# A change to a kernel

A Trainium2 kernel in Tile for eight cores. Each change is traced through the code before it is run; then its result is given, and at the end why.

## The inputs

From the reference program:

~~~python
D_MODEL = 1024
BATCH = 1
SEQ = 1024
DEPTH = 1
D_MIX = D_MODEL
DIFF_WIDTH = D_MIX // 2
DIFF_HEADS = 4
DIFF_QK_DIM = 64
DIFF_V_DIM = DIFF_WIDTH // DIFF_HEADS
NSA_WIDTH = D_MIX - DIFF_WIDTH
NSA_HEADS = 8
NSA_HEAD_DIM = NSA_WIDTH // NSA_HEADS
NSA_KV_HEADS = 2
NSA_GROUP = NSA_HEADS // NSA_KV_HEADS
CMP_BLOCK = 32
CMP_STRIDE = 16
CMP_HIDDEN = 256
SEL_BLOCK = 64
SEL_TOPK = 8
N_LOCAL_BLOCKS = 2
FORCE_BONUS = 1000.0
WINDOW = 512
Q_BLOCK = 128
SEL_Q_BLOCK = 32
RMS_EPS = 1e-6
NEG_BIG = -1e30
COL_DIFF_Q = DIFF_HEADS * 2 * DIFF_QK_DIM
COL_DIFF_K = DIFF_HEADS * 2 * DIFF_QK_DIM
COL_DIFF_V = DIFF_WIDTH
COL_DIFF_Z = DIFF_WIDTH
COL_NSA_Q = NSA_WIDTH
COL_NSA_KV = 6 * NSA_KV_HEADS * NSA_HEAD_DIM
COL_NSA_Z = NSA_WIDTH
COL_NSA_GATE = 3 * NSA_HEADS
IN_COLS = COL_DIFF_Q + COL_DIFF_K + COL_DIFF_V + COL_DIFF_Z + COL_NSA_Q + COL_NSA_KV + COL_NSA_Z + COL_NSA_GATE
kernel_name = 'hymba_diffattn_nsa_block'
_drawn_inputs = setup_float32
def setup_float32(seed: int = 0) -> dict:
    key = jax.random.key(0)
    ks = jax.random.split(key, 20)
    f32 = jnp.float32
    nrm = lambda k, shape, s: jax.random.normal(k, shape, f32) * s
    return {
        'x': nrm(ks[0], (BATCH, SEQ, D_MODEL), 1.0),
        'norm_g': 1.0 + nrm(ks[1], (DEPTH, D_MODEL), 0.02),
        'w_in': nrm(ks[2], (DEPTH, D_MODEL, IN_COLS), D_MODEL ** -0.5),
        'diff_q_norm_g': 1.0 + nrm(ks[3], (DEPTH, DIFF_QK_DIM), 0.02),
        'diff_k_norm_g': 1.0 + nrm(ks[4], (DEPTH, DIFF_QK_DIM), 0.02),
        'diff_lambda_q1': nrm(ks[5], (DEPTH, DIFF_QK_DIM), 0.1),
        'diff_lambda_k1': nrm(ks[6], (DEPTH, DIFF_QK_DIM), 0.1),
        'diff_lambda_q2': nrm(ks[7], (DEPTH, DIFF_QK_DIM), 0.1),
        'diff_lambda_k2': nrm(ks[8], (DEPTH, DIFF_QK_DIM), 0.1),
        'diff_subln_g': 1.0 + nrm(ks[9], (DEPTH, DIFF_V_DIM), 0.02),
        'nsa_q_norm_g': 1.0 + nrm(ks[10], (DEPTH, NSA_HEAD_DIM), 0.02),
        'nsa_k_norm_g': 1.0 + nrm(ks[11], (DEPTH, 3, NSA_HEAD_DIM), 0.02),
        'cmp_pos': nrm(ks[12], (DEPTH, 2, CMP_BLOCK, NSA_HEAD_DIM), 0.1),
        'cmp_w1': nrm(ks[13], (DEPTH, 2, CMP_BLOCK * NSA_HEAD_DIM, CMP_HIDDEN), (CMP_BLOCK * NSA_HEAD_DIM) ** -0.5),
        'cmp_b1': nrm(ks[14], (DEPTH, 2, CMP_HIDDEN), 0.01),
        'cmp_w2': nrm(ks[15], (DEPTH, 2, CMP_HIDDEN, NSA_HEAD_DIM), CMP_HIDDEN ** -0.5),
        'w_out': nrm(ks[16], (DEPTH, D_MIX, D_MODEL), D_MIX ** -0.5),
    }
def setup_float32(seed=0):
    import zlib
    import numpy as np
    out = dict(_drawn_inputs(seed))
    spreads = {}
    factors = {'norm_g': 3.926,
     'diff_q_norm_g': 7.458,
     'diff_k_norm_g': 8.0,
     'diff_lambda_q1': 200.0,
     'diff_lambda_q2': 2.972,
     'diff_lambda_k2': 4.558,
     'diff_subln_g': 23.568,
     'nsa_q_norm_g': 8.0,
     'nsa_k_norm_g': 8.0,
     'cmp_pos': 5.695,
     'cmp_b1': 36.641}
    for name, (base, spread) in spreads.items():
        noise = np.random.default_rng([zlib.crc32(name.encode()), seed]).standard_normal(out[name].shape)
        drawn = base * np.exp(spread * noise) if base else spread * noise
        out[name] = __import__('jax').numpy.asarray(drawn.astype(out[name].dtype))
    for name, factor in factors.items():
        out[name] = (out[name] * factor).astype(out[name].dtype)
    return out
def setup_inputs():
    return {k: jnp.asarray(v).astype(jnp.bfloat16) for k, v in setup_float32(0).items()}
~~~

## The kernel

This version passes the check below. Parts that the changes do not touch are left out, as marked.

~~~python
import collections
import itertools
from contextlib import ExitStack
import numpy as np
import concourse.bass as bass
import concourse.tile as tile
from concourse import mybir
from concourse.kernels.custom_comms.operand import DstId, remote_transfer
from concourse.libnrt import PhysicalAddress, logical_to_physical_core_id
from concourse.replica_groups import get_dma_mask_from_physical
F16, BF16, F32 = mybir.dt.float16, mybir.dt.bfloat16, mybir.dt.float32
ACT = mybir.ActivationFunctionType
OP = mybir.AluOpType
AX = mybir.AxisListType
EPS = 1e-6
BIG = 32768.0
KA = 128
C_DQ, C_DK, C_DV, C_KSW, C_KCV, C_VSW, C_NQ, C_NZ, C_NG, C_DZ, C_END = (
    0, 256, 512, 768, 896, 1024, 1152, 1408, 1664, 1688, 1944)
T_ID, T_BIG, T_BD, T_C4, T_W4, T_CMP, T_END = 0, 128, 256, 384, 512, 640, 1144
M_W, M_C, M_D, M_END = 0, 128, 640, 1152
NEG = -1e30
def input_shard_spec():
    return {}
def _rows(b0, b1):
    while b0 < b1:
        n = min(b1 - b0, {0: 4, 1: 1, 2: 2, 3: 1}[b0 % 4])
        yield b0, b0 + n
        b0 += n
def _peer(arm, r):
    phys = logical_to_physical_core_id(arm.logical - arm.logical % 8 + r, arm.node_id_4)
    return PhysicalAddress.from_phys(phys, node_id=arm.node_id_4)
def _tables():
# ... lines 34 to 44 left out
    for j in range(4):
# ... lines 46 to 49 left out
        s16[j, :, T_C4:T_C4 + 128] = np.tile(neg(posn[:, None] <= qpos[None, :]), (1, 4))
        s16[j, :, T_W4:T_W4 + 128] = np.tile(neg(posn[:, None] > qpos[None, :]), (1, 4))
        late = np.where(posn[None, :] <= qpos[:, None], 0.0, NEG)
        msk[j, :, M_W:M_W + 128] = np.tile(np.where(posn[None, :] > qpos[:, None], 0.0, NEG), (4, 1))
        msk[j, :, M_C + 384:M_C + 512] = np.tile(late, (4, 1))
# ... lines 55 to 60 left out
        f32[j, :, 0:32] = np.tile(np.eye(32), (4, 1))
        cs, ss = 16 * np.arange(63)[:, None], 64 * np.arange(16)[None, :]
        f32[j, :63, 32:48] = (cs < ss + 64) & (cs + 32 > ss)
        for T in range(2):
# ... lines 65 to 71 left out
        f32[j, :, 112] = np.tile(qpos >= 31, 4)
# ... lines 73 to 82 left out
def kernel(tc, ins, outs):
# ... lines 84 to 93 left out
    MM = nc.tensor.matmul
    nc.scalar.preload_act_table_set("natural_log_exp_and_others")
    groups = [list(range(8))]
    with tc.sbuf_pool(name="cst", bufs=1) as cst, tc.sbuf_pool(name="wk", bufs=2) as wk, \
            ExitStack() as stk:
        ps = None
        def T(shape, dt, name):
            return cst.tile(shape, dt, name=name)
        def one_ps(dt=F32, name="one"):
            return ps.tile([128, 512 if dt == F32 else 1024], dt, name=name, tag="one")
        def sm_ps(dt=F32, name="sm"):
            return ps.tile([128, 512 if dt == F32 else 1024], dt, name=name, tag="one")
        def acc_ps(name="acc"):
            return ps.tile([128, 512], F32, name=name, tag="acc", bufs=3)
# ... lines 108 to 111 left out
        wt = cst.tile([128, 8, C_END], BF16, name="wt", tag="w")
        c16 = T([128, T_END], F16, "c16")
        c32 = T([128, 120], F32, "c32")
        cm16 = T([128, M_END], BF16, "cm16")
# ... lines 116 to 121 left out
        for Th in range(2):
# ... lines 123 to 128 left out
        ld(pr2[5:9, :], ins["cmp_b1"][0].rearrange("v (h p) -> (v h) p", p=128))
        def wload(dst, n, off):
            sp(wt[:, :, dst:dst + n], w_in[:, :, bass.ds(off, n)])
        g64 = gg * 64
# ... lines 133 to 147 left out
        kS, kW = T([128, 8, 4, 32], F16, "kS"), T([128, 8, 4, 32], F16, "kW")
        kD = T([128, 4, 8, 4, 32], F16, "kD")
        qS, qW = T([128, 8, 4, 32], F16, "qS"), T([128, 8, 4, 32], F16, "qW")
        qD = T([128, 4, 8, 32], F16, "qD")
        fl = lambda ap: ap.rearrange("p b h i -> p (b h i)")
        kSf, kWf = fl(kS[:]), fl(kW[:])
        kDf = kD[:].rearrange("p h b j i -> p h (b j i)")
        qDf = qD[:].rearrange("p h b i -> p h (b i)")
# ... lines 156 to 180 left out
        ident, bigI, bd64 = c16[:, T_ID:T_ID + 128], c16[:, T_BIG:T_BIG + 128], c16[:, T_BD:T_BD + 128]
# ... lines 182 to 195 left out
        EN = mybir.EngineType
        STT = nc.vector.scalar_tensor_tensor
        TT = nc.vector.tensor_tensor
        land1 = T([128, 4, 256], F16, "land1")
        land2 = T([128, 4, 256], F16, "land2")
# ... lines 201 to 214 left out
        gv2 = T([128, 12], F32, "gv2")
# ... lines 216 to 220 left out
        def xsq(b, dve=False):
            sq = wk.tile([128, 1024], F16, name="sq")
            if dve:
                nc.vector.tensor_tensor_reduce(sq[:], xb[:, b, :], xb[:, b, :], 1.0, 0.0, OP.mult, OP.add, ssq[:, b:b + 1])
            else:
                nc.scalar.activation(sq[:], xb[:, b, :], ACT.Square, accum_out=ssq[:, b:b + 1])
            nc.scalar.activation(rx[:, b:b + 1], ssq[:, b:b + 1], ACT.Ln, bias=epsb[:, 1:2], scale=1.0 / 1024)
            nc.scalar.activation(rx[:, b:b + 1], rx[:, b:b + 1], ACT.Exp, scale=-0.5)
        def xtp(b):
            xs = wk.tile([128, 1024], F16, name="xs")
            nc.vector.tensor_scalar(xs[:], xb[:, b, :], rx[:, b:b + 1], None, OP.mult)
            tp = tps[b] = one_ps(F16, "tp")
            for dt in range(8):
                nc.tensor.transpose(tp[:, dt * 128:dt * 128 + 128], xs[:, dt * 128:dt * 128 + 128], ident)
        def xev(b):
            TT(xT[:, :, b, :], tps[b][:].rearrange("p (t q) -> p t q", t=8),
               gvf[:, 8:16].unsqueeze(2).to_broadcast([128, 8, 128]), OP.mult)
        own = lambda dt: xT[:, dt].rearrange("p b q -> p (b q)")
        def proj(c0, n, rhs):
            pt = one_ps()
            for k in range(n // 256):
                for dt in range(8):
                    MM(pt[:, 256 * k:256 * k + 256], wt[:, dt, c0 + 128 * k:c0 + 128 * k + 128], rhs(dt), start=dt == 0, stop=dt == 7)
            return pt[:, :n]
        def vproj(c0, n):
            pt = one_ps()
            for t in range(2):
                for dt in range(8):
                    MM(pt[:, n * t:n * t + n], xT[:, dt, t, :], wt[:, dt, c0:c0 + n], start=dt == 0, stop=dt == 7)
            return pt[:, :2 * n]
        def square(pt, n):
            q2 = wk.tile([128, 512], BF16, name="q2")
            nc.scalar.activation(q2[:, :n], pt, ACT.Square)
            return q2
        def rstd(q2, n):
            s_ = one_ps(name="sp")
            MM(s_[:, :n], bd64, q2[:, :n], start=True, stop=True)
            rs = wk.tile([128, 512], F32, name="rs")
            nc.scalar.activation(rs[:, :n], s_[:, :n], ACT.Ln, bias=epsb[:, 0:1])
            nc.scalar.activation(rs[:, :n], rs[:, :n], ACT.Exp, scale=-0.5)
            return rs
        def sigmoid(e):
            nc.vector.tensor_scalar(e, e, 1e18, 1.0, OP.min, OP.add)
            nc.scalar.activation(e, e, ACT.Ln)
            nc.scalar.activation(e, e, ACT.Exp, scale=-1.0)
        def group_gather(land, mine, vland=None, vmine=None):
            sem = next(sems)
            for arm in tc.SwitchCoreId([EN.Pool], n=256):
                me = arm.logical % 8
                sends, vsends = [], []
                for k in range(4):
                    pa = _peer(arm, me - me % 4 + k)
                    reach = get_dma_mask_from_physical(arm.pa.phys, pa.phys)
                    engines = [e for e in range(16) if reach >> e & 1][4 * k:4 * k + 4]
                    to = [DstId(rid=pa.rid, pnc=pa.pnc)]
                    sends.append(remote_transfer(dst_ids=to, dma_engine_mask=sum(1 << e for e in engines),
                                                 remote_sem=sem.sem, src=mine, dst=land[:, me % 4, :]))
                    for b, e in enumerate(engines if vland is not None else ()):
                        r = 32 * (me % 4)
                        vsends.append(remote_transfer(
                            dst_ids=to, dma_engine_mask=1 << e, remote_sem=sem.sem,
                            src=vmine[32 * b:32 * b + 32].rearrange("p t h d -> p (t h d)"),
                            dst=vland[r:r + 32, b].rearrange("p t h d -> p (t h d)")))
                cc.remote_dma_fused(sends)
                if vsends:
                    cc.remote_dma_fused(vsends)
            if vland is None:
                cc.wait_inc(sem, 16, acquire=[land[:]])
            else:
                cc.wait_inc(sem, 32, acquire=[land[:], vland[:]])
        def gather_first(land, mine):
            sem = next(sems)
            for arm in tc.SwitchCoreId([EN.Pool], n=256):
# ... lines 294 to 297 left out
                cc.remote_dma_fused([remote_transfer(
                    dst_ids=[DstId(rid=pa.rid, pnc=pa.pnc)],
                    dma_engine_mask=get_dma_mask_from_physical(arm.pa.phys, pa.phys),
                    remote_sem=sem.sem, src=mine, dst=land[:, me, :])])
                if me == 0:
                    cc.wait_inc(sem, total, acquire=[land[:]])
        xsq(0)
        xsq(1, True)
        xtp(0)
        prp = one_ps(name="prp")
        MM(prp[:, 0:16], pr[:, :], ident[0:16, 0:16], start=True, stop=True)
        nc.vector.tensor_copy(gvf[:], prp[:, 0:16])
        xtp(1)
        xev(0)
        for dt in range(8):
            nc.scalar.activation(xT[:, dt, 1, :], tps[1][:, 128 * dt:128 * dt + 128], ACT.Copy, scale=gvf[:, 8 + dt:9 + dt])
        prp = one_ps(name="prp")
        MM(prp[:, 0:9], pr2[:, :], ident[0:9, 0:9], start=True, stop=True)
        nc.vector.tensor_copy(gv2[:, 0:9], prp[:, 0:9])
        nc.vector.tensor_scalar(gk[:], gv2[:, 1:5], 8.0, None, OP.mult)
        kvA, kvB = T([128, 256], F16, "kvA"), T([128, 256], F16, "kvB")
        pt = proj(C_KCV, 256, own)
        for k, dst in enumerate((kvA, kvB)):
            TT(dst[:].rearrange("p (m s) -> p m s", s=4), pt.rearrange("p (m s) -> p m s", s=4),
               gvf[:, 4 * k:4 * k + 4].unsqueeze(1).to_broadcast([128, 64, 4]), OP.add)
        pk = proj(C_KSW, 256, own)
        q2k = square(pk, 256)
        hp_ = [one_ps(name="hps%d" % kv) for kv in range(2)]
        for ht in range(2):
            for s in range(8):
                src = kvA if s < 4 else kvB
                for kv in range(2):
                    sl = slice(64 * kv, 64 * kv + 64)
                    MM(hp_[kv][:, 64 * ht:64 * ht + 63], w1[sl, s, 128 * ht:128 * ht + 128],
                       src[sl, :].rearrange("p (m s) -> p s m", s=4)[:, s % 4, s // 4:s // 4 + 63],
# ... lines 333 to 341 left out
        nc.vector.memset(c16[0:1, T_C4:T_C4 + 2], 0.0)
        nc.scalar.copy(e2v[:, :, :, 0:64], pv.rearrange("p (t h d) -> p t h d", t=2, h=2))
        group_gather(land2, e2k[:], vSW, e2v)
        late_loads(sp)
        pdk = proj(C_DK, 512, own)
        q2d = square(pdk, 512)
        pdv = vproj(C_DV, 256)
        e3k = T([128, 512], F16, "e3k")
        rsd = rstd(q2d, 512)
        STT(e3k[:], pdk, gk[:, 0:1], rsd[:], OP.mult, OP.mult)
        nc.scalar.copy(e3v[:, :, :, 0:128], pdv.rearrange("p (t h d) -> p t h d", t=2, h=2))
        group_gather(land3, e3k[:], vD, e3v)
        def put_q(hp, pt, rs):
            for k in range(2):
                sl = slice(64 * k, 64 * k + 64)
                v = lambda a: a.rearrange("p (b i) -> p b i", i=32)
                STT(qS[0:64, :, 2 * hp + k, :], v(pt[sl, :256]), gv2[sl, 2:3], v(rs[sl, :256]), OP.mult, OP.mult)
        pn0 = proj(C_NQ, 256, own)
        q20 = square(pn0, 256)
        pn1 = proj(C_NQ + 128, 256, own)
        q21 = square(pn1, 256)
        put_q(0, pn0, rstd(q20, 256))
        pdq = proj(C_DQ, 512, own)
        q2q = square(pdq, 512)
        put_q(1, pn1, rstd(q21, 256))
        l2 = lambda sl: land2[sl].rearrange("p j (b i) -> p b j i", b=8)
        nc.vector.tensor_copy(qW[0:64], qS[0:64])
        zD = T([128, 2, 256], F32, "zD")
        zN = T([128, 2, 256], F32, "zN")
        gN = T([128, 2, 3, 4], F32, "gN")
        zst = {}
        def zproj(key, c0, n, t):
            pt = one_ps(name="zps")
            for dt in range(8):
                MM(pt[:, :n], xT[:, dt, t, :], wt[:, dt, c0:c0 + n], start=dt == 0, stop=dt == 7)
            th = wk.tile([128, 280], F32, name="th", bufs=4)
            zc = wk.tile([128, 256], F32, name="zc", bufs=4)
            nc.scalar.activation(th[:, :n], pt[:, :n], ACT.Exp, scale=-1.0)
            nc.scalar.copy(zc[:], pt[:, 0:256])
            sigmoid(th[:, :n])
            zst[key] = zc, th
        def zfin_n(Th):
            zc, th = zst["n", Th]
            TT(zN[:, Th, :], th[:, 0:256], zc[:], OP.mult)
            nc.vector.tensor_copy(gN[:, Th].unsqueeze(2),
                                  th[:, 256:280].rearrange("p (c g h) -> p c g h", c=3, g=2)[:, :, bass.ds(gg, 1), :])
        def zfin_d(Th):
            zc, th = zst["d", Th]
            zd = zD[:, Th, :].rearrange("p (h d) -> p h d", h=2)
            TT(zD[:, Th, :], th[:, 0:256], zc[:], OP.mult)
            TT(zd, zd, sgf[:].unsqueeze(1).to_broadcast([128, 2, 128]), OP.mult)
        def row_max(dst, lq, kf, tiles):
            m1 = None
            for k, (o, e, m) in enumerate(tiles):
                n = 128 * (e - o)
                S = one_ps(name="S")
                MM(S[:, 0:n], lq, kf[0:KA, 128 * o:128 * e], start=True, stop=True)
                d = dst
                if k + 1 < len(tiles):
                    d = wk.tile([128, 1], F32, name="m1", bufs=4)
                if m is None:
                    nc.vector.tensor_reduce(d, S[:, 0:n], AX.X, OP.max)
                else:
                    scr = wk.tile([128, 512], BF16, name="scr")
                    nc.vector.tensor_tensor_reduce(scr[:, 0:n], S[:, 0:n], cm16[:, m:m + n], 1.0,
                                                   m1[:] if m1 is not None else -3e38, OP.add, OP.max, d)
                m1 = d
        nms = {n: T([128, 8], F16, "nm" + n) for n in "wsd"}
        def nsa_max(kf, qt, win, name, Th):
            nm = nms[name]
            for b in range(4 * Th, 4 * Th + 4):
                if b < 4:
                    tiles = [(0, b + 1, M_C + 384 - 128 * b)]
                elif win:
                    tiles = [(b - 4, b, M_W), (b, b + 1, M_C + 384)]
                else:
                    tiles = [(0, 4, None), (4, b + 1, M_C + 384 - 128 * (b - 4))]
                row_max(nm[:, b:b + 1], qt[0:KA, b].rearrange("p h i -> p (h i)"), kf, tiles)
                yield
            mr = one_ps(name="mr")
            for b4 in range(4):
                MM(mr[96:97, 128 * b4:128 * b4 + 128], nm[:, 4 * Th + b4:4 * Th + b4 + 1], ident, start=True, stop=True)
            nc.scalar.mul(qt[96:97, 4 * Th:4 * Th + 4].rearrange("p b h i -> p (b h i)"), mr[96:97, :], -1.0)
            yield
        def diff_max(Th):
            nm = nms["d"]
            for c in range(4):
                row_max(nm[:, 4 * Th + c:4 * Th + c + 1], qDf[0:KA, c, 128 * Th:128 * Th + 128], kDf[:, c],
                        [(0, 4, None), (4, 8, M_D)] if Th else [(0, 4, M_D)])
                yield
            mr = one_ps(name="mr")
            for c in range(4):
                MM(mr[96:97, 128 * c:128 * c + 128], nm[:, 4 * Th + c:4 * Th + c + 1], ident, start=True, stop=True)
            nc.scalar.mul(qDf[96:97, :, 128 * Th:128 * Th + 128], mr[96:97, :].rearrange("p (h q) -> p h q", h=4), -1.0)
            yield
        def run(g):
            for _ in g:
                pass
        later = collections.deque()
        def flush():
            while later:
                later.popleft()()
        def weave(a, b, n=1):
            a, b = iter(a), iter(b)
            live = True
            while live:
                live = False
                for g, k in ((a, n), (b, 1)):
                    for _ in range(k):
                        if later:
                            later.popleft()()
                        if next(g, g) is not g:
                            live = True
        hq = one_ps(name="hq")
        for j in range(4):
            MM(hq[:, 0:256], ident, land1[:, j, :], start=j == 0, stop=j == 3)
        u = T([128, 2, 256], F32, "u")
        TT(u[:, 0, :].rearrange("p (k m) -> p k m", k=4), hq[:, 0:256].rearrange("p (k m) -> p k m", k=4),
           gv2[:, 5:9].unsqueeze(2).to_broadcast([128, 4, 64]), OP.add)
        nc.scalar.activation(u[:, 1, :], u[:, 0, :], ACT.Exp, scale=-1.0)
        rsq = rstd(q2q, 512)
        l2 = lambda sl: land2[sl].rearrange("p j (b i) -> p b j i", b=8)
        nc.vector.tensor_copy(kW[0:64], l2(slice(64, 128)))
        sigmoid(u[:, 1, :])
        w0 = nsa_max(kWf, qW, True, "w", 0)
        for _ in range(4):
            next(w0)
        hT = T([128, 2, 2, 64], F16, "hT")
        TT(hT[:].rearrange("p a b m -> p (a b m)"), u[:, 0, :], u[:, 1, :], OP.mult)
        zproj(("n", 0), C_NZ, 280, 0)
        kcp = one_ps(name="kcp")
        for ht in range(2):
            MM(kcp[0:64, 0:63], w2[:, 0, ht, :], hT[:, 0, ht, 0:63], start=ht == 0, stop=ht == 1)
        for ht in range(2):
            MM(kcp[0:63, 64:128], hT[:, 1, ht, 0:63], w2[:, 1, ht, :], start=ht == 0, stop=ht == 1)
        k2 = wk.tile([64, 64], BF16, name="k2")
        nc.scalar.activation(k2[:, 0:63], kcp[0:64, 0:63], ACT.Square)
        vc = T([64, 64], F16, "vc")
        nc.vector.tensor_copy(vc[0:63, :], kcp[0:63, 64:128])
        run(w0)
        for hd in range(2):
            for c in range(2):
                sl = slice(64 * c, 64 * c + 64)
                cs_ = slice(256 * hd, 256 * hd + 256)
                STT(qDf[0:64, 2 * hd + c], pdq[sl, cs_], gv2[sl, 0:1], rsq[sl, cs_], OP.mult, OP.mult)
        ksp = one_ps(name="ksp")
        MM(ksp[0:64, 0:63], bd64[0:64, 0:64], k2[:, 0:63], start=True, stop=True)
        krs = wk.tile([64, 64], F32, name="krs")
        nc.scalar.activation(krs[:, 0:63], ksp[0:64, 0:63], ACT.Ln, bias=epsb[0:64, 0:1])
        nc.scalar.activation(krs[:, 0:63], krs[:, 0:63], ACT.Exp, scale=-0.5)
        kc = T([64, 64], F16, "kc")
        STT(kc[:, 0:63], kcp[0:64, 0:63], gk[0:64, 3:4], krs[:, 0:63], OP.mult, OP.mult)
        zproj(("n", 1), C_NZ, 280, 1)
        for hd in range(2):
            for c in range(2):
                eng = nc.gpsimd if hd else nc.vector
                eng.tensor_copy(kD[0:64, 2 * hd + c], land3[64 * c:64 * c + 64, :, 256 * hd:256 * hd + 256].rearrange(
                    "p j (b i) -> p b j i", b=8))
        nc.gpsimd.tensor_copy(kS[0:64], l2(slice(0, 64)))
        sc = one_ps(name="sc")
        MM(sc[:, 0:504], bigI, mCmp, start=True, stop=True)
        for b in range(8):
            MM(sc[:, 63 * b:63 * b + 63], qS[0:64, b].rearrange("p h i -> p (h i)"), kc[:, 0:63],
               start=False, stop=True, skip_group_check=True)
        sc3 = sc[:, 0:504].rearrange("p (b c) -> p b c", b=8)
        cm = T([128, 8], F32, "cm")
        nc.vector.tensor_reduce(cm[:], sc3, AX.X, OP.max)
        pc = T([128, 8, 63], F32, "pc")
        first = TT(pc[:], sc3, cm[:].unsqueeze(2).to_broadcast([128, 8, 63]), OP.subtract)
        nc.scalar.activation(pc[:], pc[:], ACT.Exp)
        d0 = diff_max(0)
        for _ in range(4):
            next(d0)
        zproj(("d", 0), C_DZ, 256, 0)
        zproj(("d", 1), C_DZ, 256, 1)
        run(d0)
        pre.close()
        ps = stk.enter_context(tc.psum_pool(name="ps", bufs=5))
        woT = cst.tile([128, 8, C_END], BF16, name="woT", tag="w")
        sp(woT[:, :, 0:1024], w_out.rearrange("(k p) n -> p k n", p=128))
        xres = T([128, 2, 512], BF16, "xres")
        for Th in range(2):
            for nh in range(2):
                sp(xres[64 * nh:64 * nh + 64, Th, :], x[bass.ds(pid * 64 + 512 * Th, 64), 512 * nh:512 * nh + 512])
        cs = T([128, 8], F32, "cs")
        nc.vector.tensor_reduce(cs[:], pc[:], AX.X, OP.add)
        nc.vector.reciprocal(cs[:], cs[:])
        TT(cs[:, 0:1], cs[:, 0:1], c32[:, 112:113], OP.mult)
        TT(pc[:], pc[:], cs[:].unsqueeze(2).to_broadcast([128, 8, 63]), OP.mult)
        ims = T([64, 256], F32, "ims")
        score = T([128, 2, 16], F32, "score")
        top = T([128, 2, 8], F32, "top")
        rep = T([128, 2, 16], F32, "rep")
        selb = T([128, 2, 16], F16, "selb")
        def selection():
            im = sm_ps(name="im")
            for b in range(8):
                MM(im[0:63, 32 * b:32 * b + 32], pc[:, b, :], c32[:, 0:32], start=True, stop=True)
            nc.vector.tensor_copy(ims[0:63, :], im[0:63, 0:256])
            yield
            ip = sm_ps(name="ip")
            for Th in range(2):
                MM(ip[:, 16 * Th:16 * Th + 16], ims[0:63, 128 * Th:128 * Th + 128], c32[0:63, 32:48], start=True, stop=True)
            fs = lambda t: t[:].rearrange("p t s -> p (t s)")
            TT(fs(score), ip[:, 0:32], c32[:, 48:80], OP.mult)
            TT(fs(score), fs(score), c32[:, 80:112], OP.add)
            for Th in range(2):
                nc.vector.max(top[:, Th, :], score[:, Th, :])
                nc.vector.match_replace(rep[:, Th, :], top[:, Th, :], score[:, Th, :], -5.0e4)
            nc.vector.tensor_scalar(fs(selb), fs(rep), -4.0e4, -30000.0, OP.is_gt, OP.mult)
            yield
            sp_ = sm_ps(F16, "selT")
            for Th in range(2):
                nc.tensor.transpose(sp_[0:16, 128 * Th:128 * Th + 128], selb[:, Th, :], ident)
            nc.vector.tensor_copy(
                qS[64:80], sp_[0:16, 0:256].rearrange("p (b i) -> p b i", i=32).unsqueeze(2).to_broadcast([16, 8, 4, 32]))
            yield
# ... lines 559 to 564 left out
        def lambda_():
            nc.vector.tensor_reduce(ls[:, 0:2], lp[:], AX.X, OP.add)
            nc.scalar.activation(ls[:, 2:4], ls[:, 0:2], ACT.Exp)
            STT(lam[:], ls[:, 2:3], 0.8 - 0.6, ls[:, 3:4], OP.add, OP.subtract)
        onsa = T([128, 2, 256], F32, "onsa")
        pcT = T([64, 4, 8, 32], F16, "pcT")
        pc16 = T([128, 8, 63], F16, "pc16")
        def o_cmp():
            nc.scalar.copy(pc16[:], pc[:])
            tp = sm_ps(F16, "tp")
            for b in range(8):
                nc.tensor.transpose(tp[0:63, 128 * b:128 * b + 128], pc16[:, b, :], ident)
            nc.scalar.copy(pcT[0:63].rearrange("p h b i -> p b h i"), tp[0:63, :].rearrange("p (b h i) -> p b h i", b=8, h=4))
            for Th in range(2):
                pt = sm_ps(name="oc")
                for h in range(4):
                    MM(pt[:, 64 * h:64 * h + 64], pcT[0:63, h, 4 * Th:4 * Th + 4, :].rearrange("p b i -> p (b i)"), vc[0:63, :],
                       start=True, stop=True)
                TT(onsa[:, Th, :].rearrange("p (h d) -> p h d", h=4), pt[:, 0:256].rearrange("p (h d) -> p h d", h=4),
                   gN[:, Th, 0, :].unsqueeze(2).to_broadcast([128, 4, 64]), OP.mult)
        def pack(items):
            tiles, used, cur = [], 0, []
            for key, n in items:
                if used + n > 512:
                    tiles.append((used, cur))
                    used, cur = 0, []
                cur.append((key, used))
                used += n
            tiles.append((used, cur))
            return tiles
        def attend(Th, win, score, mix):
            items = []
# ... lines 597 to 600 left out
            for used, its in pack(items):
                S = sm_ps(name="ST")
                P = wk.tile([128, 512], F16, name="P", bufs=6)
# ... lines 604 to 620 left out
            for P, its in pend:
                for (kb, lo, hi), off in its:
                    mix(P, off, kb, lo, hi)
                yield
        def nsa_out(kf, qt, br, win, name, Th, done):
            acc = acc_ps("o" + name)
            def score(sv, kb, lo, hi, first):
                MM(sv, kf[0:KA, 128 * kb:128 * kb + 128], qt[0:KA, lo:hi].rearrange("p b h i -> p h b i"),
                   start=first, stop=True, skip_group_check=True)
            def mix(P, off, kb, lo, hi):
                new = kb + 4 if win and kb > 0 else 99
                for l0, l1, st in ((lo, min(hi, new), kb == 0), (max(new, lo), hi, True)):
                    for m0, m1 in _rows(l0, l1):
                        for h in range(4):
                            c0 = off + 32 * ((hi - lo) * h + m0 - lo)
                            MM(acc[32 * (m0 - 4 * Th):32 * (m1 - 4 * Th), 65 * h:65 * h + 65],
                               P[:, c0:c0 + 32 * (m1 - m0)], vSW[:, kb % 4, kb // 4, br, :],
                               start=st and h == 0, stop=True, skip_group_check=True)
            yield from attend(Th, win, score, mix)
            later.append(lambda: done(acc))
        def combine(acc, Th, br):
            a = acc[:, 0:260].rearrange("p (h d) -> p h d", h=4)
            li = wk.tile([128, 4], F32, name="li")
            nc.vector.reciprocal(li[:].unsqueeze(2), a[:, :, 64:65])
            nc.vector.tensor_tensor(li[:], li[:], gN[:, Th, br, :], OP.mult)
            tmp = wk.tile([128, 4, 64], F32, name="tmp")
            nc.vector.tensor_tensor(tmp[:], a[:, :, 0:64], li[:].unsqueeze(2).to_broadcast([128, 4, 64]), OP.mult)
            o = onsa[:, Th, :].rearrange("p (h d) -> p h d", h=4)
            TT(o, o, tmp[:], OP.add)
        def diff_out(Th, od_out, done):
            accs = [acc_ps("oD%d" % hd) for hd in range(2)]
            def score(sv, kb, lo, hi, first):
                for c in range(4):
                    MM(sv[:, c], kDf[0:KA, c, 128 * kb:128 * kb + 128], qD[0:KA, c, lo:hi],
                       start=first and c == 0, stop=True, skip_group_check=True)
            def mix(P, off, kb, lo, hi):
                for hc in range(4):
                    hd, c = divmod(hc, 2)
                    for m0, m1 in _rows(lo, hi):
                        c0 = off + 32 * ((hi - lo) * hc + m0 - lo)
                        MM(accs[hd][32 * (m0 - 4 * Th):32 * (m1 - 4 * Th), 129 * c:129 * c + 129],
                           P[:, c0:c0 + 32 * (m1 - m0)], vD[:, kb % 4, kb // 4, hd, :],
                           start=kb == 0 and c == 0, stop=True, skip_group_check=True)
            yield from attend(Th, False, score, mix)
            a = [t[:, 0:258].rearrange("p (c d) -> p c d", c=2) for t in accs]
            li = wk.tile([128, 2, 2], F32, name="liD")
            od = wk.tile([128, 2, 128], F32, name="od")
            so = wk.tile([128, 4], F32, name="so")
            t1 = wk.tile([128, 2, 128], F32, name="t1")
            def inverse():
                for hd in range(2):
                    nc.vector.reciprocal(li[:, hd, :].unsqueeze(2), a[hd][:, :, 128:129])
                nc.vector.tensor_scalar(li[:, :, 1], li[:, :, 1], lam[:], None, OP.mult)
                for r in range(2):
                    nc.scalar.activation(t1[:, r, :], a[r][:, 1, 0:128], ACT.Copy, scale=li[:, r, 1:2])
            def difference():
                for r in range(2):
                    STT(od[:, r, :], a[r][:, 0, 0:128], li[:, r, 0:1], t1[:, r, :], OP.mult, OP.subtract)
                    t2 = wk.tile([128, 128], F32, name="t2")
                    nc.scalar.activation(t2[:], od[:, r, :], ACT.Square, accum_out=so[:, r:r + 1])
                nc.scalar.activation(so[:, 2:4], so[:, 0:2], ACT.Ln, bias=epsb[:, 1:2], scale=1.0 / 128)
                nc.scalar.activation(so[:, 2:4], so[:, 2:4], ACT.Exp, scale=-0.5)
            def norm():
                for r in range(2):
                    STT(od_out[:, 128 * r:128 * r + 128], od[:, r, :], so[:, 2 + r:3 + r],
                        zD[:, Th, 128 * r:128 * r + 128], OP.mult, OP.mult)
                done()
            later.extend((inverse, difference, norm))
        def exchange(src, name):
            r_ = recv[name]
            sem = next(sems)
            inc = cc.remote_dma_broadcast_einops(r_[:], src, remote_sem=sem, rearrange="R (S a) f -> S (R a) f")
            cc.wait_inc(sem, inc, acquire=[r_[:]])
        ov = out.rearrange("(t r q) d -> t q r d", t=2, r=8)
        o0 = T([128, 512], F16, "o0")
        oD1, oN1 = T([128, 256], F16, "oD1"), T([128, 256], F16, "oN1")
        pos = {}
        def out_part(Th, r, k0):
            if Th not in pos:
                pos[Th] = acc_ps("po")
            oT = wk.tile([128, 4, 16, 4], F16, name="oT", bufs=4)
            tp = sm_ps(F16, "tpo")
            for f in range(2):
                nc.tensor.transpose(tp[:, 128 * f:128 * f + 128], r[:, 128 * f:128 * f + 128], ident)
            for f in range(2):
                nc.vector.tensor_copy(oT[:, f::2].rearrange("p k a j -> p k j a"),
                                      tp[:, 128 * f:128 * f + 128].rearrange("p (g j a) -> p g j a", g=2, j=4))
            yield
            for k in range(4):
                for nh in range(2):
                    MM(pos[Th][64 * nh:64 * nh + 64, 0:512], oT[:, k].rearrange("p a j -> p (a j)"),
                       woT[:, k0 + k, 512 * nh:512 * nh + 512], start=k0 + k == 0, stop=True, skip_group_check=True)
                if k % 2:
                    yield
        def write(Th):
            res = T([128, 512], BF16, f"res{Th}")
            TT(res[:], pos[Th][:], xres[:, Th, :], OP.add)
            every = everys[Th]
            gather_first(every, res[:])
            with tc.If(pid == 0):
                for nh in range(2):
                    nc.sync.dma_start(ov[Th][:, :, 512 * nh:512 * nh + 512], every[64 * nh:64 * nh + 64])
        def nsa_fin(Th, dst):
            TT(dst, onsa[:, Th, :], zN[:, Th, :], OP.mult)
        def fin_s0(acc):
            combine(acc, 0, 1)
            nsa_fin(0, o0[:, 256:512])
            exchange(o0[:], "r0")
        def fin_s1(acc):
            combine(acc, 1, 1)
            nsa_fin(1, oN1[:])
            exchange(oN1[:], "rN1")
        def out0():
            yield from out_part(0, recv["r0"][:, 0:256], 0)
            yield from out_part(0, recv["r0"][:, 256:512], 4)
            write(0)
            yield from out_part(1, recv["rD1"][:], 0)
        chain = itertools.chain
        zfin_n(0)
        lambda_()
        later.extend((lambda: zfin_n(1), lambda: zfin_d(0), lambda: zfin_d(1)))
        sel = selection()
        def oc():
            o_cmp()
            yield
        def step(g):
            next(g)
            yield
        weave(chain(nsa_out(kWf, qW, 1, True, "w", 0, lambda a: combine(a, 0, 2)),
                    diff_out(0, o0, lambda: None)),
              chain(step(sel), step(oc()), nsa_max(kWf, qW, True, "w", 1), step(sel), step(sel)))
        weave(nsa_out(kWf, qW, 1, True, "w", 1, lambda a: combine(a, 1, 2)),
              chain(nsa_max(kSf, qS, False, "s", 0), diff_max(1)))
        run(nsa_out(kSf, qS, 0, False, "s", 0, fin_s0))
        weave(diff_out(1, oD1, lambda: exchange(oD1[:], "rD1")), nsa_max(kSf, qS, False, "s", 1))
        weave(nsa_out(kSf, qS, 0, False, "s", 1, fin_s1), out0())
        flush()
        run(out_part(1, recv["rN1"][:], 4))
        write(1)
        man.__exit__(None, None, None)
~~~

## The check

Each version is built for the chip and then run in the instruction-level simulator with its race detector on. The run must end, and the outputs must be finite and agree with the reference within bounds. A version can fail by a data race, a semaphore race, a deadlock, NaN or inf, wrong values, a read of memory that it has not written, or a refusal by the build. The simulator fills memory that was never written with NaN and refuses most reads of bytes that still belong to an earlier tile. Tile gives a tile its slot at its first write; tiles of one tag take their slots in the order in which the code first writes them, while other ready work may be reordered; a deadlock over slots is found when the kernel is built.

## Change 1, to the kernel above

~~~diff
--- before.py
+++ after.py
@@ -303,10 +303,16 @@
                     cc.wait_inc(sem, total, acquire=[land[:]])
         xsq(0)
         xsq(1, True)
+        warm = one_ps(name="warm")
+        def warm_up(n):
+            for _ in range(n):
+                MM(warm[:, 0:384], ident, c16[:, 0:384], start=True, stop=True)
+        warm_up(10)
         xtp(0)
         prp = one_ps(name="prp")
         MM(prp[:, 0:16], pr[:, :], ident[0:16, 0:16], start=True, stop=True)
         nc.vector.tensor_copy(gvf[:], prp[:, 0:16])
+        warm_up(4)
         xtp(1)
         xev(0)
         for dt in range(8):
@@ -316,6 +322,7 @@
         nc.vector.tensor_copy(gv2[:, 0:9], prp[:, 0:9])
         nc.vector.tensor_scalar(gk[:], gv2[:, 1:5], 8.0, None, OP.mult)
         kvA, kvB = T([128, 256], F16, "kvA"), T([128, 256], F16, "kvB")
+        warm_up(6)
         pt = proj(C_KCV, 256, own)
         for k, dst in enumerate((kvA, kvB)):
             TT(dst[:].rearrange("p (m s) -> p m s", s=4), pt.rearrange("p (m s) -> p m s", s=4),
@@ -351,21 +358,29 @@
         STT(e3k[:], pdk, gk[:, 0:1], rsd[:], OP.mult, OP.mult)
         nc.scalar.copy(e3v[:, :, :, 0:128], pdv.rearrange("p (t h d) -> p t h d", t=2, h=2))
         group_gather(land3, e3k[:], vD, e3v)
-        def put_q(hp, pt, rs):
-            for k in range(2):
-                sl = slice(64 * k, 64 * k + 64)
-                v = lambda a: a.rearrange("p (b i) -> p b i", i=32)
-                STT(qS[0:64, :, 2 * hp + k, :], v(pt[sl, :256]), gv2[sl, 2:3], v(rs[sl, :256]), OP.mult, OP.mult)
-        pn0 = proj(C_NQ, 256, own)
-        q20 = square(pn0, 256)
-        pn1 = proj(C_NQ + 128, 256, own)
-        q21 = square(pn1, 256)
-        put_q(0, pn0, rstd(q20, 256))
+        pnq = proj(C_NQ, 512, own)
+        q2n = square(pnq, 512)
+        hq = one_ps(name="hq")
+        for j in range(4):
+            MM(hq[:, 0:256], ident, land1[:, j, :], start=j == 0, stop=j == 3)
+        u = T([128, 2, 256], F32, "u")
+        TT(u[:, 0, :].rearrange("p (k m) -> p k m", k=4), hq[:, 0:256].rearrange("p (k m) -> p k m", k=4),
+           gv2[:, 5:9].unsqueeze(2).to_broadcast([128, 4, 64]), OP.add)
+        nc.scalar.activation(u[:, 1, :], u[:, 0, :], ACT.Exp, scale=-1.0)
         pdq = proj(C_DQ, 512, own)
+        rsn = rstd(q2n, 512)
+        for h in range(4):
+            sl, c0 = slice(64 * (h % 2), 64 * (h % 2) + 64), 256 * (h // 2)
+            v = lambda a: a.rearrange("p (b i) -> p b i", i=32)
+            STT(qS[0:64, :, h, :], v(pnq[sl, c0:c0 + 256]), gv2[sl, 2:3], v(rsn[sl, c0:c0 + 256]), OP.mult, OP.mult)
+        sigmoid(u[:, 1, :])
         q2q = square(pdq, 512)
-        put_q(1, pn1, rstd(q21, 256))
         l2 = lambda sl: land2[sl].rearrange("p j (b i) -> p b j i", b=8)
         nc.vector.tensor_copy(qW[0:64], qS[0:64])
+        nc.vector.tensor_copy(kW[0:64], l2(slice(64, 128)))
+        hT = T([128, 2, 2, 64], F16, "hT")
+        TT(hT[:].rearrange("p a b m -> p (a b m)"), u[:, 0, :], u[:, 1, :], OP.mult)
+        later = collections.deque()
         zD = T([128, 2, 256], F32, "zD")
         zN = T([128, 2, 256], F32, "zN")
         gN = T([128, 2, 3, 4], F32, "gN")
@@ -378,8 +393,8 @@
             zc = wk.tile([128, 256], F32, name="zc", bufs=4)
             nc.scalar.activation(th[:, :n], pt[:, :n], ACT.Exp, scale=-1.0)
             nc.scalar.copy(zc[:], pt[:, 0:256])
-            sigmoid(th[:, :n])
             zst[key] = zc, th
+            later.append(lambda: sigmoid(th[:, :n]))
         def zfin_n(Th):
             zc, th = zst["n", Th]
             TT(zN[:, Th, :], th[:, 0:256], zc[:], OP.mult)
@@ -391,24 +406,30 @@
             TT(zD[:, Th, :], th[:, 0:256], zc[:], OP.mult)
             TT(zd, zd, sgf[:].unsqueeze(1).to_broadcast([128, 2, 128]), OP.mult)
         def row_max(dst, lq, kf, tiles):
-            m1 = None
             for k, (o, e, m) in enumerate(tiles):
                 n = 128 * (e - o)
                 S = one_ps(name="S")
                 MM(S[:, 0:n], lq, kf[0:KA, 128 * o:128 * e], start=True, stop=True)
-                d = dst
-                if k + 1 < len(tiles):
-                    d = wk.tile([128, 1], F32, name="m1", bufs=4)
+                d = dst[:, k:k + 1]
                 if m is None:
                     nc.vector.tensor_reduce(d, S[:, 0:n], AX.X, OP.max)
                 else:
                     scr = wk.tile([128, 512], BF16, name="scr")
-                    nc.vector.tensor_tensor_reduce(scr[:, 0:n], S[:, 0:n], cm16[:, m:m + n], 1.0,
-                                                   m1[:] if m1 is not None else -3e38, OP.add, OP.max, d)
-                m1 = d
-        nms = {n: T([128, 8], F16, "nm" + n) for n in "wsd"}
+                    nc.vector.tensor_tensor_reduce(scr[:, 0:n], S[:, 0:n], cm16[:, m:m + n], 1.0, -3e38, OP.add, OP.max, d)
+                yield
+        nms = {n: T([128, 8, 2], F16, "nm" + n) for n in "wsd"}
+        def max_row(name, Th, put):
+            nm = nms[name][:, 4 * Th:4 * Th + 4]
+            if Th:
+                TT(nm[:, :, 0:1], nm[:, :, 0:1], nm[:, :, 1:2], OP.max)
+            yield
+            mr = one_ps(name="mr")
+            for k in range(4):
+                MM(mr[96:97, 128 * k:128 * k + 128], nm[:, k, 0:1], ident, start=True, stop=True)
+            yield
+            put(mr[96:97, :])
+            yield
         def nsa_max(kf, qt, win, name, Th):
-            nm = nms[name]
             for b in range(4 * Th, 4 * Th + 4):
                 if b < 4:
                     tiles = [(0, b + 1, M_C + 384 - 128 * b)]
@@ -416,28 +437,18 @@
                     tiles = [(b - 4, b, M_W), (b, b + 1, M_C + 384)]
                 else:
                     tiles = [(0, 4, None), (4, b + 1, M_C + 384 - 128 * (b - 4))]
-                row_max(nm[:, b:b + 1], qt[0:KA, b].rearrange("p h i -> p (h i)"), kf, tiles)
-                yield
-            mr = one_ps(name="mr")
-            for b4 in range(4):
-                MM(mr[96:97, 128 * b4:128 * b4 + 128], nm[:, 4 * Th + b4:4 * Th + b4 + 1], ident, start=True, stop=True)
-            nc.scalar.mul(qt[96:97, 4 * Th:4 * Th + 4].rearrange("p b h i -> p (b h i)"), mr[96:97, :], -1.0)
-            yield
+                yield from row_max(nms[name][:, b], qt[0:KA, b].rearrange("p h i -> p (h i)"), kf, tiles)
+            yield from max_row(name, Th, lambda r: nc.scalar.mul(
+                qt[96:97, 4 * Th:4 * Th + 4].rearrange("p b h i -> p (b h i)"), r, -1.0))
         def diff_max(Th):
-            nm = nms["d"]
             for c in range(4):
-                row_max(nm[:, 4 * Th + c:4 * Th + c + 1], qDf[0:KA, c, 128 * Th:128 * Th + 128], kDf[:, c],
-                        [(0, 4, None), (4, 8, M_D)] if Th else [(0, 4, M_D)])
-                yield
-            mr = one_ps(name="mr")
-            for c in range(4):
-                MM(mr[96:97, 128 * c:128 * c + 128], nm[:, 4 * Th + c:4 * Th + c + 1], ident, start=True, stop=True)
-            nc.scalar.mul(qDf[96:97, :, 128 * Th:128 * Th + 128], mr[96:97, :].rearrange("p (h q) -> p h q", h=4), -1.0)
-            yield
+                yield from row_max(nms["d"][:, 4 * Th + c], qDf[0:KA, c, 128 * Th:128 * Th + 128], kDf[:, c],
+                                   [(0, 4, None), (4, 8, M_D)] if Th else [(0, 4, M_D)])
+            yield from max_row("d", Th, lambda r: nc.scalar.mul(
+                qDf[96:97, :, 128 * Th:128 * Th + 128], r.rearrange("p (h q) -> p h q", h=4), -1.0))
         def run(g):
             for _ in g:
                 pass
-        later = collections.deque()
         def flush():
             while later:
                 later.popleft()()
@@ -452,22 +463,6 @@
                             later.popleft()()
                         if next(g, g) is not g:
                             live = True
-        hq = one_ps(name="hq")
-        for j in range(4):
-            MM(hq[:, 0:256], ident, land1[:, j, :], start=j == 0, stop=j == 3)
-        u = T([128, 2, 256], F32, "u")
-        TT(u[:, 0, :].rearrange("p (k m) -> p k m", k=4), hq[:, 0:256].rearrange("p (k m) -> p k m", k=4),
-           gv2[:, 5:9].unsqueeze(2).to_broadcast([128, 4, 64]), OP.add)
-        nc.scalar.activation(u[:, 1, :], u[:, 0, :], ACT.Exp, scale=-1.0)
-        rsq = rstd(q2q, 512)
-        l2 = lambda sl: land2[sl].rearrange("p j (b i) -> p b j i", b=8)
-        nc.vector.tensor_copy(kW[0:64], l2(slice(64, 128)))
-        sigmoid(u[:, 1, :])
-        w0 = nsa_max(kWf, qW, True, "w", 0)
-        for _ in range(4):
-            next(w0)
-        hT = T([128, 2, 2, 64], F16, "hT")
-        TT(hT[:].rearrange("p a b m -> p (a b m)"), u[:, 0, :], u[:, 1, :], OP.mult)
         zproj(("n", 0), C_NZ, 280, 0)
         kcp = one_ps(name="kcp")
         for ht in range(2):
@@ -478,12 +473,10 @@
         nc.scalar.activation(k2[:, 0:63], kcp[0:64, 0:63], ACT.Square)
         vc = T([64, 64], F16, "vc")
         nc.vector.tensor_copy(vc[0:63, :], kcp[0:63, 64:128])
-        run(w0)
-        for hd in range(2):
-            for c in range(2):
-                sl = slice(64 * c, 64 * c + 64)
-                cs_ = slice(256 * hd, 256 * hd + 256)
-                STT(qDf[0:64, 2 * hd + c], pdq[sl, cs_], gv2[sl, 0:1], rsq[sl, cs_], OP.mult, OP.mult)
+        rsq = rstd(q2q, 512)
+        w0 = nsa_max(kWf, qW, True, "w", 0)
+        for _ in range(4):
+            next(w0)
         ksp = one_ps(name="ksp")
         MM(ksp[0:64, 0:63], bd64[0:64, 0:64], k2[:, 0:63], start=True, stop=True)
         krs = wk.tile([64, 64], F32, name="krs")
@@ -492,8 +485,12 @@
         kc = T([64, 64], F16, "kc")
         STT(kc[:, 0:63], kcp[0:64, 0:63], gk[0:64, 3:4], krs[:, 0:63], OP.mult, OP.mult)
         zproj(("n", 1), C_NZ, 280, 1)
+        run(w0)
         for hd in range(2):
             for c in range(2):
+                sl = slice(64 * c, 64 * c + 64)
+                cs_ = slice(256 * hd, 256 * hd + 256)
+                STT(qDf[0:64, 2 * hd + c], pdq[sl, cs_], gv2[sl, 0:1], rsq[sl, cs_], OP.mult, OP.mult)
                 eng = nc.gpsimd if hd else nc.vector
                 eng.tensor_copy(kD[0:64, 2 * hd + c], land3[64 * c:64 * c + 64, :, 256 * hd:256 * hd + 256].rearrange(
                     "p j (b i) -> p b j i", b=8))
@@ -513,6 +510,12 @@
         for _ in range(4):
             next(d0)
         zproj(("d", 0), C_DZ, 256, 0)
+        cs = T([128, 8], F32, "cs")
+        nc.vector.tensor_reduce(cs[:], pc[:], AX.X, OP.add)
+        nc.vector.reciprocal(cs[:], cs[:])
+        TT(cs[:, 0:1], cs[:, 0:1], c32[:, 112:113], OP.mult)
+        TT(pc[:], pc[:], cs[:].unsqueeze(2).to_broadcast([128, 8, 63]), OP.mult)
+        next(d0)
         zproj(("d", 1), C_DZ, 256, 1)
         run(d0)
         pre.close()
@@ -523,11 +526,6 @@
         for Th in range(2):
             for nh in range(2):
                 sp(xres[64 * nh:64 * nh + 64, Th, :], x[bass.ds(pid * 64 + 512 * Th, 64), 512 * nh:512 * nh + 512])
-        cs = T([128, 8], F32, "cs")
-        nc.vector.tensor_reduce(cs[:], pc[:], AX.X, OP.add)
-        nc.vector.reciprocal(cs[:], cs[:])
-        TT(cs[:, 0:1], cs[:, 0:1], c32[:, 112:113], OP.mult)
-        TT(pc[:], pc[:], cs[:].unsqueeze(2).to_broadcast([128, 8, 63]), OP.mult)
         ims = T([64, 256], F32, "ims")
         score = T([128, 2, 16], F32, "score")
         top = T([128, 2, 8], F32, "top")
@@ -736,9 +734,8 @@
             write(0)
             yield from out_part(1, recv["rD1"][:], 0)
         chain = itertools.chain
-        zfin_n(0)
         lambda_()
-        later.extend((lambda: zfin_n(1), lambda: zfin_d(0), lambda: zfin_d(1)))
+        later.extend((lambda: zfin_n(0), lambda: zfin_n(1), lambda: zfin_d(0), lambda: zfin_d(1)))
         sel = selection()
         def oc():
             o_cmp()
~~~

### Trace

**Step 1. The hunks in order.**
- Warm-up: a new PSUM tile `warm` (tag "one") and 20 matmuls of 384 columns from `ident` and `c16[:, 0:384]`.
- Q projection: `pn0`/`pn1` become one `pnq` of 512 columns. `hq`, `u`, `hT`, the `kW` copy and `later` move up. The `qS` writes become a loop over four heads.
- `zproj`: `sigmoid(th)` is no longer issued in place. It is appended to `later`.
- `row_max` becomes a generator with one F16 column per tile. `nms` grows to [128, 8, 2], and `max_row` is new.
- The old `hq`/`u` block is removed, `rsq` and `w0` are started later, and the `qDf` writes join the `kD` loop.
- `cs` and the scaling of `pc` move before `pre.close()`, with an extra `next(d0)`.
- Tail: the direct `zfin_n(0)` is removed and becomes an entry of `later`.

**Step 2. Warm-up.** Is the output legal, and are its inputs written? 384 FP32 columns are 1536 bytes, inside one 2 KiB bank. `T_ID`, `T_BIG` and `T_BD` cover columns 0 to 384 of `c16`, and the old transposes already need `ident`. The later `nc.vector.memset(c16[0:1, T_C4:T_C4 + 2], 0.0)` touches columns 384 and 385, which the warm-up does not read. Each matmul has `start=True`, so nothing accumulates, and nobody reads `warm`. Its last write precedes `proj(C_KCV, 256, own)`. Until then the tag also hands out two `tp` and two `prp` tiles. The size of the first pool is not printed, but the later projection code holds comparable numbers.

**Step 3. The 512-column projection.** For k=0 the weights are columns 1152 to 1280 and the output is 0:256. For k=1 they are 1280 to 1408 and 256:512, ending exactly at `C_NZ` = 1408. The second group's `start` lies in the same bank as the finished first group. The Trainium skill's PSUM page says that such a start clears the written bits over the bank, not the data, so the closed first half stays intact.

Head mapping: the old code wrote head `2 * hp + k` from rows 64k of projection hp. The new loop takes rows `64 * (h % 2)` and columns `256 * (h // 2)`. Heads 0, 1, 2 and 3 give (0,0), (64,0), (0,256) and (64,256), which is the same mapping. `rsn` has 512 columns from `rstd(q2n, 512)`, and the `rs` tile has 512. The values agree.

**Step 4. Moved `hq`, `u`, `hT`, `kW`.** `land1` is gathered in the left-out part before `group_gather(land2, ...)`. The hidden product in `u[:, 0, :]` passes through `ACT.Exp` into `u[:, 1, :]`, then `sigmoid(u[:, 1, :])`, then `hT`, in that order. `l2` is defined just above the `kW` copy, and `land2` has its wait inside `group_gather`. The order holds.

**Step 5. Row maxima.** Is a column of `nm` read without being written? With Th=0, `nsa_max` has one tile per b and writes column 0; `max_row` skips the TT since `if Th:` is false. With Th=1, both the window and the other branch have two tiles, and `diff_max(1)` has `(0, 4, None), (4, 8, M_D)`. Both columns are therefore written before `TT(nm[:, :, 0:1], ..., nm[:, :, 1:2], OP.max)`. The max of two partial maxima equals the old chained maximum, apart from F16 rounding of the partials, which the final value had already. `MM` takes `nm[:, k, 0:1]` against `ident`, both F16. Each `row_max` yields once per tile, so four `next(w0)` calls cover b = 0 to 3, and four `next(d0)` calls cover c = 0 to 3.

**Step 6. Scaling of `pc`.** `cs` is reduced after the Exp of `pc` and before `selection()` reads it. `c32` is a constant, loaded in `late_loads(sp)`, which the code calls before the moved lines. The move changes no producer.

**Step 7. Lifetime of `th` and `zc`.** Four `zproj` calls take four slots each (`bufs=4`). Every lambda captures the `th` and `n` of its own call. No fifth tile of either tag appears, so delaying the sigmoids creates no wait for a slot.

**Step 8. The order of `later`.** Does every reader of `zN`, `gN` and `zD` still come after its writer? At the first `weave`, the printed lines give this queue:
1. sigmoid n0
2. sigmoid n1
3. sigmoid d0
4. sigmoid d1
5. `zfin_n(0)`
6. `zfin_n(1)`
7. `zfin_d(0)`
8. `zfin_d(1)`

No `flush()` is called before the weave; `run` does not pop.

`weave` pops one entry before each `next`, with n=1:
- Trip 1: pop 1, `next(a)`; pop 2, `next(b)` runs `step(sel)`, the first part of `selection`.
- Trip 2: pop 3, `next(a)`; pop 4, `next(b)` resumes and ends `step(sel)`, then enters `step(oc())`, whose `next(g)` runs all of `o_cmp()`.

At this point four entries are gone, all sigmoids. Neither `zfin_n` has run.

**Step 9. What `o_cmp` reads.** For Th 0 and 1 it issues a TT with `gN[:, Th, 0, :].unsqueeze(2).to_broadcast([128, 4, 64])`. The only printed writer of `gN` is the `tensor_copy` in `zfin_n`, entries 5 and 6, popped in trip 3. Formerly `zfin_n(0)` ran directly and `zfin_n(1)` was popped in trip 1, so both preceded `o_cmp` in trip 2.

Could scheduling rescue it? Tile derives dependencies from program order. The later copy into `gN` is a write after this read and must follow it, so reordering cannot put the copy first. `gN` comes from `T(...)` with its own name and is not written elsewhere, so at the read it has no contents. `attend` is partly left out; its printed lines do not drain `later`, and nothing there is assumed.

**Step 10. Remaining places.** `combine(a, 0, 2)` is appended behind entry 8, so its read of `gN` comes after `zfin_n(0)`. `zN` is read by `nsa_fin` from `fin_s0`, appended much later. `zD` is read in `norm`, appended after entries 7 and 8. Only `o_cmp` loses its order.

**Step 11. Forecast.** The projections, maxima and moved blocks hold. The lengthened queue puts `o_cmp` ahead of both writes of `gN`, on every schedule. The first fault met should be the read of `gN`, an on-chip tile that has never been written. NaN in `onsa` would be only its consequence.

Verdict before the run: it reads memory that it has not written, or goes out of bounds (chance of passing: 4 in 100).

### Result

The version read memory that it had not written, or went out of bounds.

~~~text
concourse.bass_interp.WorkerFailure: Worker process crashed during simulation: 1 (exit code 1), 2 (exit code 1), 3 (exit code 1), 4 (exit code 1)
Worker 1 raised RuntimeError: Attempt to read data for sbuf tensor gN_1761 (id: 62) accessed memory that's uninitialized
(The other workers' errors are in this exception's `raised`, and on stderr.)
~~~

## Trying a fix

Steps 8 and 9 found it: the uninitialized sbuf tensor gN_1761 (id: 62), named by Worker 1, is `gN`, read by `o_cmp` after four sigmoid pops. Queueing both `zfin_n` calls right behind the two "n" sigmoids restores their order and keeps everything deferred.

~~~diff
--- before.py
+++ after.py
@@ -486,4 +486,5 @@
         STT(kc[:, 0:63], kcp[0:64, 0:63], gk[0:64, 3:4], krs[:, 0:63], OP.mult, OP.mult)
         zproj(("n", 1), C_NZ, 280, 1)
+        later.extend((lambda: zfin_n(0), lambda: zfin_n(1)))
         run(w0)
         for hd in range(2):
@@ -736,5 +737,5 @@
         chain = itertools.chain
         lambda_()
-        later.extend((lambda: zfin_n(0), lambda: zfin_n(1), lambda: zfin_d(0), lambda: zfin_d(1)))
+        later.extend((lambda: zfin_d(0), lambda: zfin_d(1)))
         sel = selection()
         def oc():
~~~

The queue becomes two "n" sigmoids, two `zfin_n`, two "d" sigmoids, two `zfin_d`. The fourth pop, `zfin_n(1)`, comes just before the `next(b)` that runs `o_cmp`, so both halves of `gN` are written. The queue keeps eight entries and no pool tile's first write moves, so the slot order that already built is unchanged. The margin is exactly one pop. A value error or race after `o_cmp`, hidden so far, is the remaining risk. Chance of passing: 88 in 100.

The patched version passed the check.

The run confirms that the reordered queue cures the fault: the two `zfin_n` entries changed places with the two "d" sigmoids, which are now the fifth and sixth entries, and no deferral was given up. It was not run on a chip. "no pool tile's first write moves" is false: the first writes of `gN` and `zN` move ahead of `o_cmp`, but `T(...)` names each separately. "The margin is exactly one pop" is false too: no pop is spare.

## Why change 1 failed

Dependencies follow the order in which the code writes its instructions: a write issued after a read must follow that read. This comes from the Tile model, applied to the printed queue. In the kernel that passed, `zfin_n(0)` ran directly and `zfin_n(1)` was the first pop, so both came before `o_cmp`.

A chip would be harmed too (not run): the TT in `o_cmp` would multiply by whatever SBUF held, and `onsa` would carry that into the output.

The trace in hindsight. The forecast was right. Steps 8 and 9 decided it by counting the pops before `o_cmp`. Step 2 left open whether the first PSUM pool, whose size is not printed, has room for `warm`; the run reached the simulator, so the build accepted it. Step 9 set aside the left-out part of `attend`; the result agrees with the printed pops. The patched version passed with the warm-up, the projections, the maxima and the delayed sigmoids in place, though no run tested any of these hunks alone.

To carry over. When work is put on a deferred first-in-first-out queue, or entries are added ahead of a producer, count the pops up to each reader that runs directly and check that its producer has already been popped.
